# A change to a kernel

A Trainium2 kernel in raw Bass. Each change is traced through the code before it is run; then its result is given, and at the end why.

## The inputs

From the reference program:

~~~python
D_MODEL = 1024
BATCH = 1
SEQ = 256
DEPTH = 1
CTX_LEN = 256
GRID_W = 64
N_HEADS = 8
HEAD_DIM = 64
D_ATTN = N_HEADS * 2 * HEAD_DIM
D_HYENA = D_MODEL
SHORT_CONV = 3
FILTER_EMB = 33
FILTER_ORDER = 64
DECAY_TARGET = 1e-2
FAST_DECAY_PCT = 0.3
SLOW_DECAY_PCT = 1.5
D_FF = 2816
ROPE_THETA = 10000.0
Q_BLOCK = 128
N_MOD = 9
N_PROJ = 3 * D_HYENA + 3 * D_ATTN + 2 * D_MODEL
SPLITS = (3 * D_HYENA, 3 * D_HYENA + D_ATTN, 3 * D_HYENA + 2 * D_ATTN, 3 * D_HYENA + 3 * D_ATTN)
EPS = 1e-6
RWKV_HEAD = 64
RWKV_HEADS = 8
RWKV_DIM = RWKV_HEADS * RWKV_HEAD
W_LORA = 64
A_LORA = 64
G_LORA = 128
DECAY_SCALE = math.exp(-0.5)
LNX_EPS = 64e-5
ATT_HEADS = 8
ATT_KV_HEADS = 2
ATT_HEAD = 64
ATT_DIM = ATT_HEADS * ATT_HEAD
KV_DIM = ATT_KV_HEADS * ATT_HEAD
WINDOW = 128
BLOCK = 128
NEG_INF = -1e30
N_EXPERTS = 16
CAPACITY_FACTOR = 2
EXPERT_FF = 1024
NORM_EPS = 1e-6
RWKV_COLS = 3 * RWKV_DIM + G_LORA + 2 * W_LORA + 2 * A_LORA
_drawn_inputs = setup_inputs
def setup_inputs(seed=0):
    out = dict(first_inputs(seed))
    for name, value in second_inputs(seed + 1).items():
        if name != "x":
            out[name + "_2"] = value
    return out
def setup_inputs(seed=0):
    import zlib
    import numpy as np
    out = dict(_drawn_inputs(seed))
    spreads = {}
    factors = {'norm_g': 3.218,
     'hy_conv_b': 47.46,
     'filt_b1': 5.152,
     'filt_b2': 4.894,
     'filt_b3': 3.166,
     'filt_freq': 8.0,
     'lambda_q1': 5.025,
     'lambda_k1': 7.134,
     'subln_g': 92.349,
     'w_up_f_2': 3.54,
     'w_up_b_2': 3.886,
     'k_k_2': 200.0,
     'ln_x_b_2': 7.825,
     'attn_sink_2': 14.864,
     'a_up_f_2': 2.703,
     'a_up_b_2': 2.935,
     'k_a_2': 3.783,
     'ln_x_w_2': 2.955}
    for name, (base, spread) in spreads.items():
        noise = np.random.default_rng([zlib.crc32(name.encode()), seed]).standard_normal(out[name].shape)
        drawn = base * np.exp(spread * noise) if base else spread * noise
        out[name] = jnp.asarray(drawn.astype(out[name].dtype))
    for name, factor in factors.items():
        out[name] = (out[name] * factor).astype(out[name].dtype)
    return out
~~~

## The kernel

This version passes the check below. Parts that the changes do not touch are left out, as marked.

~~~python
import math
import numpy as np
import concourse.bass as bass
from concourse import mybir
from contextlib import ExitStack
P = 128
D = 1024
T = 256
KD = D // P
D_FF = 2816
FT = D_FF // P
N_MOD = 9
# ... lines 13 to 34 left out
H = P // 2
Q = P // 4
N_LEV = 6
# ... lines 38 to 89 left out
    i, q_ = at
    return a * q_ + b if i is None else i * (4 * a) + (a * (2 + q_) + b)
def set_count(at, a, b=0):
    i, q_ = at
# ... lines 94 to 110 left out
def turned_back(s, lv, d):
    return 4 * ((N_LEV - 1) * s + lv - 1) + 2 * d + 2
# ... lines 113 to 116 left out
def constants():
# ... lines 118 to 169 left out
    for flip in (False, True):
        for lv in range(N_LEV):
            m = 1 << lv
            a, b = (u, s) if flip else (s, u)
            full = (a // (2 * m) == b // (2 * m)) & (a // m % 2 == 0) & (b // m % 2 == 1)
            lev.append(np.concatenate([full[:H, :H], full[H:, H:]], axis=0))
# ... lines 176 to 178 left out
    eye2 = np.concatenate([np.eye(H), np.eye(H)], axis=0)
# ... lines 180 to 182 left out
N_MASKS = 2 * 4 * P + 2 * N_LEV * H + H + 2 * T
# ... lines 184 to 275 left out
def build(nc, dram, out_dram):
# ... lines 277 to 280 left out
    mult, add, sub, mx_op, mn_op = ALU.mult, ALU.add, ALU.subtract, ALU.max, ALU.min
    ds = bass.ds
    ctx = ExitStack()
    with ctx:
# ... lines 285 to 403 left out
        level = masks[:, 1024:1024 + 2 * N_LEV * H].rearrange("p (l n) -> p l n", n=H)
        eye2 = masks[:, 1024 + 2 * N_LEV * H:1024 + 2 * N_LEV * H + H]
# ... lines 406 to 428 left out
        AM = page(19, 8192, 512)
        XT = page(4, 1024, H)
        EB = page(4.5, 1024, H)
        Vtok = page(5, 1024, 512)
        wkv = page(5.5, 1024, 256)
        Xw = page(10, 1024, H)
        NL = page(10.5, 1024, H)
        Pw = page(11, 1024, H)
        AD = page(14.5, 1024, H)
# ... lines 438 to 569 left out
        x_init = sem("x_init")
        x_first = sem("x_first")
        xt_ready = sem("xt_ready")
        nl_ready = sem("nl_ready")
        ad_ready = sem("ad_ready")
# ... lines 575 to 610 left out
        def evacuated(eng, stage, b, k):
            eng.wait_ge(evac[b], FILLS[stage][b] + k + 1)
# ... lines 613 to 615 left out
            def do(self, ins):
                self.n += 1
                ins.then_inc(self.s, 1)
            def settle(self):
                self.eng.wait_ge(self.s, self.n)
# ... lines 621 to 654 left out
        def _(sp):
# ... lines 656 to 730 left out
            for n, (lo, hi) in enumerate(((0, 4), (4, 6), (6, 7), (7, 8))):
                o = slice(lo * D, hi * D)
# ... lines 733 to 742 left out
        def _(pool):
# ... lines 744 to 761 left out
            pool.wait_ge(slab_loaded[0], 16)
            nc.gpsimd.tensor_tensor(in_s1[0], w[:, 8:12, :], w[:, 12:16, :], add).then_inc(ws_ready, 1)
            pool.wait_ge(ws_ready, 1)
            nc.gpsimd.tensor_tensor(in_s2[0], in_s1[0], w[:, 0:4, :], sub).then_inc(ws_ready, 1)
            nc.gpsimd.tensor_tensor(w[:, 8:12, :], w[:, 0:4, :], w[:, 8:12, :], sub).then_inc(ws_ready, 1)
            pool.wait_ge(ws_ready, 2)
            nc.gpsimd.tensor_tensor(in_s4[0], w[:, 4:8, :], in_s2[0], sub).then_inc(ws_ready, 1)
            sum_squares(2, T)
            sum_squares(4, T)
            pool.wait_ge(h_ready, 3 * KD)
            nc.gpsimd.tensor_tensor(kv_t1, kv_t3, h1[:, 0:4, 0:T], sub).then_inc(ht_ready, 1)
            nc.gpsimd.tensor_tensor(kv_t3, h1[:, 4:8, T:2 * T], kv_t3, sub).then_inc(ht_ready, 1)
            pool.wait_ge(ht_ready, 7)
            nc.gpsimd.tensor_tensor(kv_t2, h1[:, 4:8, T:2 * T], kv_t1, sub).then_inc(ht_ready, 1)
            pool.wait_ge(ht_ready, 9)
            nc.gpsimd.tensor_tensor(kv_t4, h1[:, 4:8, 0:T], kv_t2, sub).then_inc(ht_ready, 1)
            for n in range(8):
                slab, s, made = SLAB0["k"] + n, n % 2, 4 * FT + 4 * n
                w0, w1, w2, w3 = kv_blocks(n)
                pool.wait_ge(slab_loaded[slab % RING], 16 * (slab // RING + 1))
                if n > 1:
                    pool.wait_ge(ws_used, FT + n - 1)
                nc.gpsimd.tensor_tensor(kv_s1[s], w2, w3, add).then_inc(ws_ready, 1)
                pool.wait_ge(ws_ready, made + 1)
                nc.gpsimd.tensor_tensor(kv_s2[s], kv_s1[s], w0, sub).then_inc(ws_ready, 1)
                nc.gpsimd.tensor_tensor(w2, w0, w2, sub).then_inc(ws_ready, 1)
                pool.wait_ge(ws_ready, made + 2)
                nc.gpsimd.tensor_tensor(kv_s4[s], w1, kv_s2[s], sub).then_inc(ws_ready, 1)
            pool.wait_ge(y_ready, 4)
            t1, t2, t3, t4 = (gate_tok[:, 4 * n:4 * n + 4, :] for n in range(4))
            first, second = slice(0, P), slice(P, T)
            nc.gpsimd.tensor_tensor(t1, h1[:, 0:4, second], h1[:, 0:4, first], sub).then_inc(tt_ready, 1)
            nc.gpsimd.tensor_tensor(t3, h1[:, 4:8, second], h1[:, 0:4, second], sub).then_inc(tt_ready, 1)
            pool.wait_ge(tt_ready, 1)
            nc.gpsimd.tensor_tensor(t2, h1[:, 4:8, second], t1, sub).then_inc(tt_ready, 1)
            pool.wait_ge(tt_ready, 3)
            nc.gpsimd.tensor_tensor(t4, h1[:, 4:8, first], t2, sub).then_inc(tt_ready, 1)
            for r in (6, 8, 10, 12):
                sum_squares(r, P)
            kd256 = page(4, 2048, 256)
            pool.wait_ge(mu_ready, 1)
            for n in range(4, 8):
                evacuated(pool, "lora", *lora_at(n))
            for d in range(2):
                for j in range(4):
                    nc.gpsimd.tensor_scalar(kd256[:, 4 * d + j, :], iclr[:, 4 * d + j, :], c("ka", j), tiny[:, 28 + j:29 + j],
                                            mult, add).then_inc(kd_scaled, 1)
            pool.wait_ge(kkr_ready, 1)
            for d in range(2):
                pool.wait_ge(kd_scaled, 4 * d + 4)
                nc.gpsimd.tensor_tensor(kd256[:, 4 * d:4 * d + 4, :], kd256[:, 4 * d:4 * d + 4, :], US[:, US_K:US_K + 4, :], mult)\
                    .then_inc(kd_ready, 1)
            pool.wait_ge(keys_ready, 1)
            nc.gpsimd.memset(page(19, 2048), 0.0).then_inc(am_zero, 1)
            pool.wait_ge(keys_ready, 2)
            nc.gpsimd.memset(page(21, 4096), 0.0).then_inc(am_zero, 1)
            pool.wait_ge(keys_ready, 3)
            nc.gpsimd.memset(page(20, 2048), 0.0).then_inc(am_zero, 1)
            nc.gpsimd.tensor_tensor(rkk, kd256[:, 0:4, :], kd256[:, 4:8, :], add).then_inc(rk_step, 1)
            pool.wait_ge(rk_step, 1)
            for j in range(4):
                nc.gpsimd.tensor_scalar(rkk[:, j, :], rkk[:, j, :], c("rk", j), None, mult).then_inc(rk_step, 1)
# ... lines 824 to 830 stand in the diff
                    pool.wait_ge(ad_ready, 2 * s + d + 1)
                    nc.gpsimd.tensor_tensor(NL[:, u8, :], AD[:, u8, :],
                                            level[:, N_LEV * d:N_LEV * d + 1, :].to_broadcast([P, 8, H]), mult)\
                        .then_inc(nl_ready, 1)
                for lv in range(1, N_LEV):
                    for d in range(2):
# ... lines 837 to 842 stand in the diff
                                                level[:, N_LEV * d + lv:N_LEV * d + lv + 1, :].to_broadcast([P, 8, H]),
                                                mult).then_inc(nl_ready, 1)
            pool.wait_ge(router_in, 16)
            nc.gpsimd.tensor_tensor(router_v, router_v, c("nffn", 0, 8).unsqueeze(2).to_broadcast([P, KD, N_EXP]), mult)\
                .then_inc(router_ready, 1)
            got(pool, "batt", 7, 0)
            nc.gpsimd.tensor_tensor(gdiag, ident.unsqueeze(1).to_broadcast([P, KD, P]),
                                    c("nffn", 0, 8).unsqueeze(2).to_broadcast([P, KD, P]), mult).then_inc(router_ready, 1)
            sum_squares(13, P, KD - 1)
            sum_squares(14, P, KD - 1)
            evacuated(pool, "moe", 2, 3 * N_GROUPS + 1)
            pool.wait_ge(fin_scaled, 2)
            nc.gpsimd.tensor_tensor(outb[:, 0:2, :], outb[:, 0:2, :], sd[:, 0:T].unsqueeze(1).to_broadcast([P, 2, T]), mult)\
                .then_inc(out_pool, 1)
        @block.tensor
        def _(pe):
            mm = nc.tensor.matmul
            st = Stream(pe, slab_loaded, slab_started, ring, RING)
            def product(out, k_tiles, rhs, last_sem=None, norm=None, arrived=None):
                for k in range(k_tiles):
                    if norm is not None:
                        pe.wait_ge(h_ready, KD * norm + k + 1)
                    if arrived is not None:
                        arrived(k)
                    w, first = st.block()
                    ins = mm(out, lhsT=w, rhs=rhs(k), start=k == 0, stop=k == k_tiles - 1)
                    if first:
                        ins.then_inc(slab_started, 1)
                if last_sem is not None:
                    ins.then_inc(last_sem, 1)
            def stat(r, j, n):
                ready, used, at = sums(r)
                pe.wait_ge(ready, KD * at + j + 1)
                if j == 0:
                    pe.wait_ge(evac[4], norm_fill(r))
                mm(ps[4][:, 0:n], lhsT=ones, rhs=square_slot(r, j, n), start=j == 0, stop=j == 7)\
                    .then_inc(used if j < 7 else full[4], 1)
            def stat_of_sum(r, n):
                pe.wait_ge(oacc_ready if r in OUT_SUMS else xacc_ready, sums(r)[2] + 1)
                if r:
                    pe.wait_ge(evac[4], norm_fill(r))
                mm(ps[4][:, 0:n], lhsT=ones, rhs=sum_slot(r, n), start=True, stop=True).then_inc(full[4], 1)
            def tiles(stage, count, k_tiles, rhs, n=T, norm=None, after=None):
                for t in range(count):
                    b = t % 4
                    take(pe, stage, b, t // 4)
                    product(ps[b][:, 0:n], k_tiles, rhs, full[b], norm if t == 0 else None)
                    if after:
                        after(t)
            def ada_sums(stage, k, kp):
                if kp == 0:
                    take(pe, stage, 7, k)
                pe.wait_ge(head_in[4 * k + kp], 16)
                slab = head_flat[4 * k + kp]
                for q_ in range(4):
                    half, par = q_ // 2, q_ % 2
                    ins = mm(ps[7][32 * q_:32 * q_ + 32, :], lhsT=cond_v[:, 2 * kp + par, :],
                             rhs=slab[:, par * D + half * 512:par * D + half * 512 + 512],
                             start=kp == 0, stop=kp == KD // 2 - 1)
                if kp == KD // 2 - 1:
                    ins.then_inc(full[7], 1)
            def ada_columns(stage, k, k_rows):
# ... lines 905 to 1366 left out
                if hi == KD:
                    ins.then_inc(full[b], 1)
            for s in range(2):
                for d in range(2):
                    ch = d if s == 0 else 1 - d
                    for j in range(4):
                        row = 8 * d + 2 * j + ch
                        for half, keys in enumerate((BT, KT)):
                            for par in range(2):
                                b, r0 = 2 * (j % 2) + par, 64 * par
                                if half == 0:
                                    take(pe, f"am{s}", b, 2 * d + j // 2)
                                ins = mm(ps[b][:, half * T:half * T + T], lhsT=keys[r0:r0 + 64, row, :],
                                         rhs=QQw[r0:r0 + 64, row, :], start=True, stop=True)
                                if half:
                                    ins.then_inc(full[b], 1)
                lo64, hi64 = slice(0, H), slice(H, P)
                if s == 0:
                    evacuated(pe, "toks", 5, 2)
                    evacuated(pe, "toks", 6, 2)
                    gate2(0, 0, 3)
                    for d in range(2):
                        take(pe, "wv0", 2 + 4 * d, 0)
                    for b in range(4):
                        evacuated(pe, "am0", b, 3)
                    for hd in range(HEADS):
                        for d, near in enumerate((lo64, hi64)):
                            mm(ps[2 + 4 * d][near, 64 * hd:64 * hd + 64], lhsT=AM[near, 8 * d + hd, 256 + near.start:256 + near.stop],
                               rhs=Vtok[near, d, 64 * hd:64 * hd + 64], start=True, stop=True)
                    for hd in range(HEADS):
                        for d, far in enumerate((hi64, lo64)):
                            ins = mm(ps[2 + 4 * d][far, 64 * hd:64 * hd + 64], lhsT=AM[:, 8 * d + hd, 256 + far.start:256 + far.stop],
                                     rhs=Vtok[:, d, 64 * hd:64 * hd + 64], start=True, stop=True)
                            if hd == HEADS - 1:
                                ins.then_inc(full[2 + 4 * d], 1)
                else:
                    for d in range(2):
                        evacuated(pe, "tail0", (1, 6)[d], 0)
                        for par in range(2):
                            take(pe, "wv1", 2 + 4 * d + par, 0)
                    for b in range(4):
                        evacuated(pe, "am1", b, 3)
                    for j in range(4):
                        for d in range(2):
                            for par in range(2):
                                hd = 2 * j + par
                                mm(ps[2 + 4 * d + par][:, 64 * j:64 * j + 64], lhsT=AM[:, 8 * d + hd, 256:384],
                                   rhs=Vtok[:, 1 - d, 64 * hd:64 * hd + 64], start=True, stop=False)
                        for d in range(2):
                            row = 8 * d + 2 * j + 1 - d
                            for par, r64 in enumerate((lo64, hi64)):
                                b = 2 + 4 * d + par
                                ins = mm(ps[b][:, 64 * j:64 * j + 64], lhsT=QQ[r64, 2 * row, :], rhs=state_v[r64, d, j, :],
                                         start=False, stop=True)
                                if j == 3:
                                    ins.then_inc(full[b], 1)
                def diagonal(out, d, lhs, rhs):
                    for hd in range(HEADS):
                        for q_ in range(2):
                            r64 = slice(H * q_, H * q_ + H)
                            ins = mm(out[r64, H * hd:H * hd + H], lhsT=lhs[r64, 8 * d + hd, :],
                                     rhs=rhs[r64, 8 * d + hd, :], start=True, stop=True)
                    return ins
                for lv in range(1, N_LEV):
                    for d in range(2):
                        b = 3 * d
                        pe.wait_ge(nl_ready, s * 2 * N_LEV + lv * 2 + d + 1)
                        if lv == 1:
                            pe.wait_ge(x_first, 2 * s + d + 1)
                        else:
                            evacuated(pe, f"inv{s}", (1, 5)[d], lv - 2)
                        take(pe, f"inv{s}", b, lv - 1)
                        diagonal(ps[b], d, NL, Xw).then_inc(full[b], 1)
                    for d in range(2):
                        b, bx = 3 * d, (1, 5)[d]
                        evacuated(pe, f"inv{s}", b, lv - 1)
                        if lv > 1:
                            pe.wait_ge(xt_ready, turned_back(s, lv - 1, d))
                        take(pe, f"inv{s}", bx, lv - 1)
                        diagonal(ps[bx], d, XT, Pw).then_inc(full[bx], 1)
                for d in range(2):
                    evacuated(pe, f"inv{s}", (1, 5)[d], 4)
                    take(pe, f"inv{s}", 3 * d, 5)
                for hd in range(HEADS):
                    for d in range(2):
                        r64, o64 = (lo64, hi64)[::1 - 2 * d]
                        ins = mm(ps[3 * d][o64, H * hd:H * hd + H], lhsT=AM[r64, 8 * d + hd, o64],
                                 rhs=Xw[r64, 8 * d + hd, :], start=True, stop=True)
                        if hd == HEADS - 1:
                            ins.then_inc(full[3 * d], 1)
                gate2(2 * s, 3 - 3 * s, 6 - 2 * s)
                for d in range(2):
                    evacuated(pe, f"inv{s}", 3 * d, 5)
                    pe.wait_ge(xt_ready, turned_back(s, N_LEV - 1, d))
                    take(pe, f"inv{s}", (2, 6)[d], 0)
                for hd in range(HEADS):
                    for d in range(2):
                        r64, o64 = (hi64, lo64)[::1 - 2 * d]
                        ins = mm(ps[(2, 6)[d]][o64, H * hd:H * hd + H], lhsT=Pw[r64, 8 * d + hd, :],
                                 rhs=XT[r64, 8 * d + hd, :], start=True, stop=True)
                        if hd == HEADS - 1:
                            ins.then_inc(full[(2, 6)[d]], 1)
                gate2(2 * s, 6 - 2 * s, KD - s)
                for d in range(2):
                    for b in (2 + 4 * d, 3 + 4 * d)[:1 + s]:
                        evacuated(pe, f"wv{s}", b, 0)
                    take(pe, f"tail{s}", 2 + d, 0)
                for hd in range(HEADS):
                    for d, near in enumerate((lo64, hi64)):
                        mm(ps[2 + d][near, 64 * hd:64 * hd + 64], lhsT=XT[near, 8 * d + hd, :], rhs=Wsb[d][near, hd, :],
                           start=True, stop=True)
                if s:
                    gate2(2, KD - 1, KD)
                gate2(2 * s + 1, 0, 3)
                for d in range(2):
                    evacuated(pe, f"inv{s}", (2, 6)[d], 0)
                for hd in range(HEADS):
                    for d, far in enumerate((hi64, lo64)):
                        ins = mm(ps[2 + d][far, 64 * hd:64 * hd + 64], lhsT=EB[:, 8 * d + hd, :], rhs=Wsb[d][:, hd, :],
                                 start=True, stop=True)
                        if hd == HEADS - 1:
                            ins.then_inc(full[2 + d], 1)
                gate2(2 * s + 1, 3)
                for d in range(2):
                    ch = d if s == 0 else 1 - d
                    evacuated(pe, f"tail{s}", 2 + d, 0)
                    take(pe, f"tail{s}", 5 * d, 0)
                    for j in range(4):
                        row = 8 * d + 2 * j + ch
                        heads = [(2 * j + par, ps[5 * d][64 * par:64 * par + 64, j * P:j * P + P]) for par in range(2)]
                        for hd, o in heads:
                            mm(o, lhsT=Vtok[:, ch, 64 * hd:64 * hd + 64], rhs=AM[:, 8 * d + hd, 384:512],
                               start=True, stop=False)
                        for hd, o in heads:
                            ins = mm(o, lhsT=nU[d][:, hd, :], rhs=AM[:, 8 * d + hd, 128:256], start=False, stop=s == 0)
                        if s:
                            for r64, (hd, o) in zip((lo64, hi64), heads):
                                ins = mm(o, lhsT=state_v[r64, d, j, :], rhs=QQ[r64, 2 * row + 1, :], start=False, stop=True)
# ... lines 1505 to 1804 left out
        def _(act):
# ... lines 1806 to 2034 left out
            for t in range(1, 3):
                leave("ffn2_out", 11, y3, t, P, P)
            root(10, P)
            for t in range(3, KD):
                leave("ffn2_out", 11, y3, t, P, P)
            root(11, P)
            x_squares(12, 5, P)
            root(12, P)
            act.wait_ge(mu_ready, 1)
            def lora_out(n):
                which, d, half = n // 4, n // 2 % 2, n % 2
                b, use = lora_at(n)
                got(act, "lora", b, use)
                for q_ in range(2):
                    j = 4 * d + 2 * half + q_
                    ins = A((sig256, iclr)[which][:, j, :], ps[b][:, q_ * T:q_ * T + T], ACT.Sigmoid,
                            bias=c(("w0", "a0")[which], j))
                ins.then_inc(evac[b], 1)
            def decays(d):
                act.wait_ge(logs_ready, d + 1)
                o = slice(8 * d, 8 * d + 8)
                inc = (D1, D2)[d]
                A(Eneg[:, o, :], inc[:, o, :], ACT.Exp, scale=DECAY_SCALE)
                A(Eexc[:, o, :], (D2, D1)[d][:, o, :], ACT.Exp, scale=(-DECAY_SCALE, DECAY_SCALE)[d])
                A(Einc[:, o, :], inc[:, o, :], ACT.Exp, scale=-DECAY_SCALE)
                A(scl[:, 4 * d:4 * d + 4], scl[:, 4 * d:4 * d + 4], ACT.Exp, scale=-DECAY_SCALE).then_inc(exps_ready, 1)
            for t in range(15):
                b, use = shift_at(t)
                got(act, "shift", b, use)
                A(US[:, t, :], ps[b][:, 0:T], ACT.Copy, scale=rt[:, 256 + t:257 + t]).then_inc(us_scaled, 1)
                if t == 6:
                    evacuated(act, "shift", 0, 0)
                    A(US[:, 0, :], US[:, 0, :], ACT.Tanh).then_inc(act_us, 1)
                    act.wait_ge(kkr_ready, 1)
                    A(gsq_kk, kkr_flat, ACT.Square).then_inc(kksq_ready, 1)
                elif t == 8:
                    act.wait_ge(ss_ready, 1)
                    A(nrm, nrm, ACT.Sqrt).then_inc(nrm_ready, 1)
                if 8 <= t < 12:
                    for n in range(2 * t - 16, 2 * t - 14):
                        lora_out(n)
                elif t >= 13:
                    decays(t - 13)
            for t in range(5):
                b = AQ_BANKS[t]
                got(act, "aq", b, 0)
                A(qa[:, t, :] if t < 4 else ka, ps[b][:, 0:T], ACT.Copy, scale=0.125 if t < 4 else 1.0).then_inc(evac[b], 1)
            act.wait_ge(keys_ready, 1)
            for k in range(3):
                if k == 2:
                    b = AQ_BANKS[5]
                    got(act, "aq", b, 0)
                    A(va, ps[b][:, 0:T].rearrange("p (k n) -> p k n", n=P), ACT.Copy).then_inc(evac[b], 1)
                for b in (5, 6):
                    got(act, "toks", b, k)
                    dst = Vtok[:, b - 5, :] if k == 0 else toks[:, 2 * (k - 1) + b - 5, :]
                    A(dst, ps[b][:, :], ACT.Copy).then_inc(evac[b], 1)
            evacuated(act, "shift", *shift_at(14))
            A(US[:, US_G, :], US[:, US_G, :], ACT.Sigmoid).then_inc(g_ready, 1)
            def gate2(t):
                stage, b, k = gate2_at(t)
                got(act, stage, b, k)
                A((gates2_kept if t < 2 else gates2)[:, t, :], ps[b][:, 0:T], ACT.Copy).then_inc(evac[b], 1)
            for s in range(2):
                if s:
                    act.wait_ge(nl_ready, 2 * N_LEV)
                for d in range(2):
                    for b in range(4):
                        evacuated(act, f"am{s}", b, 2 * d + 1)
                    for q_ in range(2):
                        r64, u8 = slice(H * q_, H * q_ + H), slice(8 * d, 8 * d + 8)
                        ins = A(AD[r64, u8, :], AM[r64, u8, H * q_:H * q_ + H], ACT.Copy)
                    ins.then_inc(ad_ready, 1)
                for d in range(2):
                    if s:
                        got(act, "tail0", 2 + d, 0)
                    for par in range(1 + s):
                        b = 2 + 4 * d + par
                        got(act, f"wv{s}", b, 0)
                        if s:
                            dst, src = Wsb[d].rearrange("p (j r) n -> p j r n", r=2)[:, :, par, :], ps[b][:, 0:256].rearrange("p (j n) -> p j n", n=64)
                        else:
                            dst, src = Wsb[d], ps[b][:, :].rearrange("p (h n) -> p h n", n=64)
                        A(dst, src, ACT.Copy).then_inc(evac[b], 1)
                for use in range(N_LEV - 1):
                    for d in range(2):
                        got(act, f"inv{s}", 3 * d, use)
                        A(Pw[:, 8 * d:8 * d + 8, :], ps[3 * d][:, :].rearrange("p (i n) -> p i n", n=H), ACT.Copy)\
                            .then_inc(evac[3 * d], 1)
                for d in range(2):
                    far = (slice(H, P), slice(0, H))[d]
                    got(act, f"inv{s}", 3 * d, 5)
                    A(Pw[far, 8 * d:8 * d + 8, :], ps[3 * d][far, :].rearrange("p (i n) -> p i n", n=H), ACT.Copy)\
                        .then_inc(evac[3 * d], 1)
                for d in range(2):
                    near, far = (slice(0, H), slice(H, P))[::1 - 2 * d]
                    if s:
                        got(act, "tail0", 2 + d, 0)
                    act.wait_ge(xt_ready, turned_back(s, N_LEV - 1, d))
                    A(EB[far, 8 * d:8 * d + 8, :], XT[far, 8 * d:8 * d + 8, :], ACT.Copy)
                    got(act, f"inv{s}", (2, 6)[d], 0)
                    A(EB[near, 8 * d:8 * d + 8, :], ps[(2, 6)[d]][near, :].rearrange("p (i n) -> p i n", n=H), ACT.Copy,
                      scale=-1.0).then_inc(evac[(2, 6)[d]], 1)
                gate2(2 * s)
                got(act, f"tail{s}", 2, 0)
                A(nU[0], ps[2][:, :].rearrange("p (h n) -> p h n", n=64), ACT.Copy, scale=-1.0).then_inc(evac[2], 1)
                gate2(2 * s + 1)
            for i in range(2):
                got(act, "gn", 2 + i, 0)
                A(g_out[:, i * 512:i * 512 + 512], ps[2 + i][:, :], ACT.Copy).then_inc(evac[2 + i], 1)
            for i in range(2):
                evacuated(act, "gn", i, 0)
            A(gsq, dev, ACT.Square).then_inc(gsq_ready, 1)
            for i in range(2):
                got(act, "gn", 5 + i, 1)
                A(gsd[:, i * 512:i * 512 + 512], ps[5 + i][:, :], ACT.Sqrt, bias=eps[:, 1:2], scale=1.0 / 64)\
                    .then_inc(evac[5 + i], 1)
            def band_exps(n):
                act.wait_ge(nm_ready, HEADS + n + 1)
                o, head = 2 * (n % 2), n // 2 + 4 * (n % 2)
                for qb in range(2):
                    A(bp[:, o + qb, :], bs[:, o + qb, :], ACT.Exp, bias=tiny[:, 16 + o + qb:17 + o + qb],
                      accum_out=tiny[:, 20 + o + qb:21 + o + qb])
                A(tiny[:, 24 + o:26 + o], tiny[:, 16 + o:18 + o], ACT.Exp, bias=c("sink", head)).then_inc(es_ready, 1)
            band_exps(0)
            for n in range(HEADS):
                if n + 1 < HEADS:
                    band_exps(n + 1)
                gate2(min(2 * n, HEADS - 4 + n) + 4)
                b = 5 + n % 2
                got(act, "batt", b, n // 2)
# ... lines 2166 to 2203 left out
            def group(i, last=False):
                for half in range(2):
                    o = slice(half * 512, half * 512 + 512)
# ... lines 2207 to 2248 left out
        def _(dve):
# ... lines 2250 to 2311 left out
            def weight_sums(at, slab):
# ... lines 2313 to 2320 left out
                tt_(in_s2[s], in_s1[s], w[:, 0:4, :], sub).then_inc(ws_ready, 1)
                tt_(w[:, 8:12, :], w[:, 0:4, :], w[:, 8:12, :], sub).then_inc(ws_ready, 1)
                dve.wait_ge(ws_ready, pair_count(at, 4, 2))
                tt_(in_s4[s], w[:, 4:8, :], in_s2[s], sub).then_inc(ws_ready, 1)
# ... lines 2325 to 2329 left out
            for n in range(3):
                if n == 2:
                    dve.wait_ge(w4_in, 16)
                    for m, op in enumerate((add, sub)):
# ... lines 2334 to 2341 left out
                do(ts_(k1, k1, ROUND, None, sub))
# ... lines 2343 to 2351 left out
            for n in range(8):
                half, tt, part = n // 4, n // 2 % 2, n % 2
                o = slice(half * 512, half * 512 + 512)
# ... lines 2355 to 2359 left out
            def ada_columns(stage, k, m):
                got(dve, stage, 6, k)
                tt_(mods[:, :].rearrange("p (m h j r) -> p m j h r", m=N_MOD, h=2, r=2)[:, m, :, :, :],
                    ps[6][:, 0:16].rearrange("p (m j h r) -> p m j h r", m=1, h=2, r=2),
                    c("b_ada", 0, 72).rearrange("p (m h j) -> p m j h", m=N_MOD, h=2)[:, m, :, :].unsqueeze(4)
                    .to_broadcast([P, 1, 4, 2, 2]), add).then_inc(evac[6], 1)
            ada_sums("ada_head", 0)
            ada_columns("ada_head", 0, slice(0, 1))
# ... lines 2368 to 2370 left out
            ada_columns("ada_head", 1, slice(1, 2))
# ... lines 2372 to 2383 left out
            tt_(in_t1, h1[:, 0:4, T:2 * T], h1[:, 0:4, 0:T], sub).then_inc(ht_ready, 1)
            dve.wait_ge(ht_ready, 1)
            for n in range(2):
                tt_(in_t2[n], h1[:, 4 + 2 * n:6 + 2 * n, T:2 * T], in_t1[:, 2 * n:2 * n + 2, :], sub).then_inc(ht_ready, 1)
            tt_(h1[:, 0:4, T:2 * T], h1[:, 4:8, T:2 * T], h1[:, 0:4, T:2 * T], sub).then_inc(ht_ready, 1)
            dve.wait_ge(ht_ready, 3)
            for n in range(2):
                tt_(in_t4[:, 2 * n:2 * n + 2, :], h1[:, 4 + 2 * n:6 + 2 * n, 0:T], in_t2[n], sub).then_inc(ht_ready, 1)
# ... lines 2392 to 2401 left out
            def ada_bias(i, turn=0):
                first, n = i * ADA_TURN + (turn * ADA_TURN + N_HEAD_MODS * KD), ADA_TURN
                dve.wait_ge(ada_used, i * (ADA_TURN + 1) + (ADA_TURN + 1) * (turn + 1))
                tt_(mods[:, ds(first * 2, 2 * n)].rearrange("p (j r) -> p j r", r=2),
                    ada_acc[:, 0:2 * n].rearrange("p (j r) -> p j r", r=2),
                    col_sb[:, ds(first + COL0["b_ada"], n)].unsqueeze(2).to_broadcast([P, n, 2]), add).then_inc(ada_used, 1)
            def hid_at(at):
                return slice(at[1], at[1] + 1) if at[0] is None else ds(at[0] * 4 + (2 + at[1]), 1)
# ... lines 2410 to 2419 left out
            def in_gate_second(at):
# ... lines 2421 to 2425 left out
                tt_(in_up[s], in_up[s], ps[c_][:, T:2 * T].unsqueeze(1).to_broadcast([P, 2, T]), add).then_inc(evac[c_], 1)
# ... lines 2427 to 2449 left out
            def token_sums():
                t1, t2, t3, t4 = (tok_t[:, 4 * n:4 * n + 4, :] for n in range(4))
                dve.wait_ge(h_ready, KD * 5)
                tt_(t1, h[:, 0:4, P:T], h[:, 0:4, 0:P], sub).then_inc(tt_ready, 1)
                tt_(t3, h[:, 4:8, P:T], h[:, 0:4, P:T], sub).then_inc(tt_ready, 1)
                dve.wait_ge(tt_ready, 6)
                tt_(t2, h[:, 4:8, P:T], t1, sub).then_inc(tt_ready, 1)
                dve.wait_ge(tt_ready, 7)
                tt_(t4, h[:, 4:8, 0:P], t2, sub).then_inc(tt_ready, 1)
            def step_sums(w, step, s, sums):
# ... lines 2460 to 2462 left out
                tt_(s2[s], s1[s], w[:, 0:4, :], sub).then_inc(sv_ready, 1)
                tt_(w[:, 8:12, :], w[:, 0:4, :], w[:, 8:12, :], sub).then_inc(sv_ready, 1)
                dve.wait_ge(sv_ready, step + 2)
                tt_(s4[s], w[:, 4:8, :], s2[s], sub).then_inc(sv_ready, 1)
# ... lines 2467 to 2477 left out
            def join_first(stage, use, done, s, p1):
                a, v = TWO_SETS[s][0], sv_sum[s]
                dve.wait_ge(sv_copied, done)
                tt_(v[:, :, 0, :], ps[a][:, P:3 * P].rearrange("p (a n) -> p a n", n=P), p1[s].to_broadcast([P, 2, P]), add)\
# ... lines 2482 to 2484 left out
            def join_second(stage, use, done, s):
# ... lines 2486 to 2490 left out
                tt_(v[:, 1, :, :], v[:, 1, :, :], ps[b][:, P:2 * P].unsqueeze(1).to_broadcast([P, 2, P]), add).then_inc(sv_seventh, 1)
# ... lines 2492 to 2637 left out
            for i in range(4):
                j, half = i // 2, i % 2
                o = slice(half * 512, half * 512 + 512)
# ... lines 2641 to 2652 left out
                do(tt_(Y[:, j, o], Y[:, j, o], rt, sub))
# ... lines 2654 to 2674 left out
            do(stt(tiny[:, 4:5], tiny[:, 3:4], LAM_INIT, tiny[:, 2:3], sub, sub))
# ... lines 2676 to 2791 left out
            def decay_logs(d):
                settle()
                o = slice(8 * d, 8 * d + 8)
                do(tt_(D1[:, o, :], cum[:, o, :], cum[:, o, 63:64].to_broadcast([P, 8, P]), sub))
                cv = cum[:, o, :].rearrange("p (j c) n -> p j c n", c=2)
                sv = scl[:, 4 * d:4 * d + 4]
                do(tt_(sv, cv[:, :, 0, 127], cv[:, :, 0, 63], sub))
                settle()
                do(tt_(sv, sv, cv[:, :, 1, 63], add))
                if d == 0:
                    ins = tt_(D2[:, o, :], D1[:, o, :], sig[:, o, :], sub)
                else:
                    ins = tt_(D2[:, o, :], sig[:, o, :], D1[:, o, :], sub)
                ins.then_inc(logs_ready, 1)
            for t in range(15):
                shifted(t)
                if t == 5:
                    kk_scaled()
                elif t == 7:
                    kk_sums()
                elif t == 9:
                    dve.wait_ge(nrm_ready, 1)
                    do(V.reciprocal(nrm, nrm))
                elif t == 11:
                    decay_sums(0)
                elif t == 12:
                    decay_logs(0)
                elif t == 13:
                    decay_sums(1)
                elif t == 14:
                    decay_logs(1)
            do(tt_(kkn256, kkr, nrm.rearrange("p (j n) -> p j n", n=T), mult))
            settle()
            r_rows = page(8, 15 * 256, P)[:, 2 * US_R:2 * US_R + 8, :]
            QQv = QQ.rearrange("p (a w) n -> p a w n", w=2)
            for n in range(4, 8):
                evacuated(dve, "lora", *lora_at(n))
            halves = [slice(8 * d, 8 * d + 8) for d in range(2)]
            for o in halves:
                do(tt_(BT[:, o, :], kkn, iclr128[:, o, :], mult))
            settle()
            for d, o in enumerate(halves):
                dve.wait_ge(exps_ready, d + 1)
                do(tt_(BT[:, o, :], BT[:, o, :], Eneg[:, o, :], mult))
            dve.wait_ge(kd_ready, 2)
            do(tt_(KT[:, 0:8, :], kdir[:, 0:8, :], Eneg[:, 0:8, :], mult))
            settle()
            tt_(KT[:, 8:16, :], kdir[:, 8:16, :], Eneg[:, 8:16, :], mult).then_inc(keys_ready, 1)
            do(tt_(QQv[:, 0:8, 0, :], kkn, Eexc[:, 0:8, :], mult))
            settle()
            tt_(QQv[:, 8:16, 0, :], kkn, Eexc[:, 8:16, :], mult).then_inc(keys_ready, 1)
            do(tt_(QQv[:, 0:8, 1, :], r_rows, Einc[:, 0:8, :], mult))
            settle()
            dve.wait_ge(keys_ready, 2)
            tt_(QQv[:, 8:16, 1, :], r_rows, Einc[:, 8:16, :], mult).then_inc(keys_ready, 1)
            dve.wait_ge(am_zero, 3)
            dve.wait_ge(masks_in, 48)
            keep_bits = keep.bitcast(mybir.dt.uint32)
            for s in range(2):
                for d in range(2):
                    for hd in range(HEADS):
                        j, par = hd // 2, hd % 2
                        b = 2 * (j % 2) + par
                        got(dve, f"am{s}", b, 2 * d + j // 2)
                        V.copy_predicated(AM[:, 8 * d + hd, :], keep_bits[:, d, :], ps[b][:, :]).then_inc(evac[b], 1)
# ... lines 2857 to 2868 stand in the diff
                    for d in range(2):
                        u8, bx = slice(8 * d, 8 * d + 8), (1, 5)[d]
                        if lv == 1:
                            dve.wait_ge(x_first, 2 * s + d + 1)
                        got(dve, f"inv{s}", bx, lv - 1)
                        tt_(Xw[:, u8, :], Xw[:, u8, :], ps[bx][:, :].rearrange("p (i n) -> p i n", n=H), sub).then_inc(evac[bx], 1)
                        evacuated(dve, f"inv{s}", bx, lv - 1)
                        if lv < N_LEV - 1:
                            V.transpose(XT[:, u8, :], Xw[:, u8, :]).then_inc(xt_ready, 2)
                            continue
                        o_row, i_row = (0, Q)[::1 - 2 * d]
                        for r0 in (0, H):
                            V.transpose(XT[r0 + o_row:r0 + o_row + Q, u8, i_row:i_row + Q], Xw[r0 + i_row:r0 + i_row + Q, u8, o_row:o_row + Q])\
                                .then_inc(xt_ready, 1)
                got(dve, f"tail{s}", 3, 0)
                ts_(nU[1], ps[3][:, :].rearrange("p (h n) -> p h n", n=64), -1.0, None, mult).then_inc(evac[3], 1)
                for d in range(2):
                    ch = d if s == 0 else 1 - d
                    w_c = wkv[:, :, ch * P:ch * P + P]
                    y_ps = ps[5 * d][:, :].rearrange("p (j n) -> p j n", n=P)
                    got(dve, f"tail{s}", 5 * d, 0)
                    if s == 0:
                        b = 5 * d + 1
                        V.tensor_copy(w_c, y_ps).then_inc(evac[5 * d], 1)
                        got(dve, "tail0", b, 0)
                        tt_(state_v[:, d, :, :], ps[b][:, 0:256].rearrange("p (j n) -> p j n", n=64),
                            scl[:, 4 * d:4 * d + 4].unsqueeze(2).to_broadcast([P, 4, 64]), mult).then_inc(evac[b], 1)
                    else:
                        evacuated(dve, "tail0", 5 - 5 * d, 0)
                        tt_(w_c, w_c, y_ps, add).then_inc(evac[5 * d], 1)
            wkv_flat = page(5.5, 1024)
            evacuated(dve, "tail1", 0, 0)
            evacuated(dve, "tail1", 5, 0)
            for i in range(2):
                o = slice(i * 512, i * 512 + 512)
                got(dve, "gn", i, 0)
                stt(dev[:, o], ps[i][:, :], -1.0 / 64, wkv_flat[:, o], mult, add).then_inc(evac[i], 1)
            US_flat = page(8, 15 * 256)
            for i in range(2):
                got(dve, "gn", 5 + i, 0)
                tt_(bonus[:, i * 512:i * 512 + 512], ps[5 + i][:, :],
                    US_flat[:, US_V * T + i * 512:US_V * T + i * 512 + 512], mult).then_inc(evac[5 + i], 1)
            def heads_out(step):
                o = slice(step % 2 * 512, step % 2 * 512 + 512)
                if step < 2:
                    evacuated(dve, "gn", 5 + step, 1)
                    do(V.reciprocal(gsd[:, o], gsd[:, o]))
                elif step < 4:
                    settle()
                    do(tt_(dev[:, o], dev[:, o], gsd[:, o], mult))
                elif step == 4:
                    settle()
                    for j in range(4):
                        do(ts_(dev[:, j * T:j * T + T], dev[:, j * T:j * T + T], c("lnw", j), c("lnb", j), mult, add))
                elif step == 5:
                    evacuated(dve, "gn", 5, 0)
                    evacuated(dve, "gn", 6, 0)
                    settle()
                    do(tt_(dev, dev, bonus, add))
                elif step == 6:
                    for i in range(2):
                        evacuated(dve, "gn", 2 + i, 0)
                    settle()
# ... lines 2932 to 2996 left out
            E16 = slice(0, N_EXP)
# ... lines 2998 to 3014 left out
            for lo, hi in ((0, GROUP), (GROUP, N_EXP)):
                for tt in range(2):
                    ins = tt_(per_expert[tt][:, lo:hi, :], iota.unsqueeze(1).to_broadcast([P, hi - lo, CAP]),
                              ps[2][:, tt * N_EXP + lo:tt * N_EXP + hi].unsqueeze(2).to_broadcast([P, hi - lo, CAP]),
# ... lines 3019 to 3027 left out
            def group(i, last=False):
                for tt in range(2):
                    ins = tt_(OHW_g[:, tt, :].rearrange("p (e r) -> p e r", r=CAP), per_expert[tt][:, ds(i * GROUP, GROUP), :],
                              aff[:, tt, ds(i * GROUP, GROUP)].unsqueeze(2).to_broadcast([P, GROUP, CAP]), mult)
                ins.then_inc(group_choice, 1)
                for half in range(2):
                    o = slice(half * 512, half * 512 + 512)
# ... lines 3035 to 3061 left out
            for q_ in range(1, 4):
                dve.wait_ge(fin_scaled, 2 * q_ + 2)
                tt_(outb[:, 2 * q_:2 * q_ + 2, :], outb[:, 2 * q_:2 * q_ + 2, :],
                    ps[1][:, 0:T].unsqueeze(1).to_broadcast([P, 2, T]), mult).then_inc(out_ready, 1)
# ... lines 3066 to 3077 left out
~~~

## The check

Each version is built for the chip and then run in the instruction-level simulator with its race detector on. The run must end, and the outputs must be finite and agree with the reference within bounds. A version can fail by a data race, a semaphore race, a deadlock, NaN or inf, wrong values, a read of memory that it has not written, or a refusal by the build. The simulator fills memory that was never written with NaN and refuses most reads of bytes that still belong to an earlier tile.

## Change 1, to the kernel above

~~~diff
--- before.py
+++ after.py
@@ -824,7 +824,7 @@
             pool.wait_ge(rk_step, 5)
             nc.gpsimd.tensor_tensor(rkk, rkk, US[:, US_R:US_R + 4, :], mult).then_inc(rk_step, 1)
             for s in range(2):
-                for d in range(2):
+                for d in range(1 + s):
                     u8 = slice(8 * d, 8 * d + 8)
                     if s:
                         got(pool, "inv0", 3 * d, 4)
@@ -837,6 +837,7 @@
                         u8 = slice(8 * d, 8 * d + 8)
                         if lv == 1:
                             pool.wait_ge(x_init, 2 * s + d + 1)
+                            pool.wait_ge(ad_ready, 2 * s + d + 1)
                         else:
                             got(pool, f"inv{s}", 3 * d, lv - 2)
                         nc.gpsimd.tensor_tensor(NL[:, u8, :], AD[:, u8, :],
@@ -2857,12 +2858,20 @@
                 eye8 = eye2.unsqueeze(1).to_broadcast([P, 8, H])
                 dve.wait_ge(rk_step, 1)
                 for d in range(2):
+                    u8 = slice(8 * d, 8 * d + 8)
+                    if d > s:
+                        for b in range(4):
+                            evacuated(dve, "am0", b, 3)
+                        for q_ in range(2):
+                            r64 = slice(H * q_, H * q_ + H)
+                            ins = tt_(NL[r64, u8, :], AM[r64, u8, H * q_:H * q_ + H],
+                                      level[r64, N_LEV * d:N_LEV * d + 1, :].to_broadcast([H, 8, H]), mult)
+                        ins.then_inc(nl_ready, 1)
+                        dve.wait_ge(nl_ready, 2)
                     dve.wait_ge(nl_ready, s * 2 * N_LEV + d + 1)
                     if s:
                         got(dve, "tail0", 2 + d, 0)
-                    tt_(XT[:, 8 * d:8 * d + 8, :], eye8, NL[:, 8 * d:8 * d + 8, :], sub).then_inc(x_init, 1)
-                for d in range(2):
-                    u8 = slice(8 * d, 8 * d + 8)
+                    tt_(XT[:, u8, :], eye8, NL[:, u8, :], sub).then_inc(x_init, 1)
                     dve.wait_ge(x_init, 2 * s + d + 1)
                     V.transpose(Xw[:, u8, :], XT[:, u8, :]).then_inc(x_first, 1)
                 for lv in range(1, N_LEV):
~~~

### Trace

1. The hunks in order.
 - Hunk 1 (Pool): `for d in range(2)` becomes `range(1 + s)`, so at s=0 Pool builds the level-0 `NL` only for d=0. It touches `NL`, `AD`, `ad_ready` and `nl_ready`.
 - Hunk 2 (Pool): at lv=1, `pool.wait_ge(ad_ready, 2 * s + d + 1)` is added.
 - Hunk 3 (DVE): at s=0, d=1, DVE waits for `evac` of banks 0 to 3. It then writes `NL[r64, 8:16, :]` in two halves from `AM` and `level`, increments `nl_ready` once and waits for 2. The two d loops (XT subtraction, Xw transpose) become one loop. It touches `NL`, `AM`, `level`, `XT`, `Xw`, `nl_ready`, `x_init` and `x_first`.

2. Totals of `nl_ready`. Before, at s=0, Pool made 2 increments at level 0 and 5*2 at levels 1 to 5, which is 12. Now Pool makes 1 + 10 and DVE makes 1, again 12. At s=1, `d > s` never holds, and Pool makes 2 + 10, so the final value is 24. ACT's `act.wait_ge(nl_ready, 2 * N_LEV)` needs all twelve, so it still means what it meant. The totals close.

3. Operands of the new DVE instruction. For q_=0 the slice is partitions 0 to 63 and AM columns 0 to 63; for q_=1 it is partitions 64 to 127 and columns 64 to 127. Output and inputs are all [64, 8, 64], and `level[r64, 0:1, :]` or `level[r64, 6:7, :]` broadcasts to that. With d=1 the row is `N_LEV * d` = 6, as Pool used. Both SBUF inputs start in the same quadrant (0 or 64), so the quadrant rule of the Trainium skill's VectorE page is kept.

4. Are the bytes of AM written when DVE reads them? `copy_predicated(AM[:, 8 * d + hd, :], ...)` increments `evac[b]`, and the last use for s=0 is 2*1+1 = 3. The added `evacuated(dve, "am0", b, 3)` for b=0..3 waits for those on each bank. ACT only copied the same diagonal blocks from AM to AD, so the values equal the ones Pool would have multiplied. `level` lies in `masks`, and DVE already passed `dve.wait_ge(masks_in, 48)`. The data source is sound.

5. Can DVE write the NL page that early? DVE at d=0 passes `dve.wait_ge(nl_ready, 1)`, so Pool's first write on that page is complete, as are all things Pool waited for before it. Rows 8:16 have no reader at s=0 until PE's lv=1. This closes for the destination.

6. Now the order around `nl_ready` at s=0.
 Pool: wait `ad_ready` >= 1, level-0 NL for d=0, increment, value 1. Then it enters lv=1, d=0: `pool.wait_ge(x_init, 1)`, `pool.wait_ge(ad_ready, 1)`, level-1 NL for d=0, increment.
 DVE: wait `nl_ready` >= 1; XT subtraction for d=0, `x_init` = 1; wait for it; transpose, `x_first` = 1. Then at d=1: the evac waits, two halves of NL, an increment, `dve.wait_ge(nl_ready, 2)`.
 Does anything keep Pool's level-1 increment behind DVE's increment? Pool's lv=1, d=0 needs only x_init=1, which DVE raises before it starts on d=1. The added `ad_ready` wait is already 1. No line orders the two, so the second increment of `nl_ready` may be Pool's level-1 one or DVE's level-0 one.

7. Consequence at DVE. `dve.wait_ge(nl_ready, 2)` is meant to cover DVE's own NL write of rows 8:16. With Pool's increment first, the value is 2 while DVE's halves may be in flight. The following `dve.wait_ge(nl_ready, s * 2 * N_LEV + d + 1)` also asks for 2 and adds nothing. Then `tt_(XT[:, u8, :], eye8, NL[:, u8, :], sub)` reads rows 8:16. The VectorE page states that the DRAIN does not make a same-engine read-after-write safe without a semaphore, so this read is also exposed as a data race.
 Timing: after x_init=1 Pool has one operation of 512 elements per partition, while DVE has a transpose of 512 and two half-partition operations of 512 each. Pool's increment may well land first, but either arrival is allowed.

8. The original did not have this: Pool alone made increments 1, 2, 3 in queue order, with both level-0 writes before its lv=1 wait. There a wait for 2 could be met by one pair only. Removing d=1 from Pool's first loop removes that ordering, and hunk 2's wait concerns `AD`, not `nl_ready`.

9. Other waits on the counter. PE at lv=1, d=0 waits for 3, meant as Pool level 0, DVE level 0 and Pool level 1 d=0. Pool's lv=1, d=1 needs x_init=2, which DVE raises behind the weak wait of step 7, so even that threshold rests partly on DVE's queue. From lv=2 on, Pool's `got(pool, "inv0", 3 * d, lv - 2)` follows PE matmuls, and the counts are regular again.

10. Does hunk 2 leave AD covered? Pool at lv=1, d=1 reads `AD[:, 8:16, :]` and now waits for `ad_ready` >= 2, which ACT raises after its d=1 copies. At s=1 the wait is redundant with level 0. This closes.

11. Deadlock? At s=0, DVE d=1 needs am0 evacuations it made itself. Pool lv=1, d=0 needs x_init=1, which DVE made earlier. Pool lv=1, d=1 needs x_init=2, which follows once `nl_ready` reaches 2 by either increment. At s=1, DVE d=0 now issues its transpose before d=1's `got(dve, "tail0", 3, 0)`; that fill comes from PE work of s=0 and does not depend on it. No cycle appears.

12. Merged loops: `V.transpose(Xw d=0)` before the XT subtraction of d=1 touches disjoint u8 rows. At s=1 the `Xw` rows of s=0 were last read by PE's inv0 work, and for d=0 `got(dve, "tail0", 2, 0)` follows it on PE for both directions. This closes.

13. Weighing. Space, operands, totals and values hold, and no hang is seen. The fault present on every schedule is the wait for `nl_ready` >= 2 on DVE, which unordered increments from Pool and DVE can meet. The unprotected NL read on DVE follows from it and comes later. A detector should name the semaphore race first, with a data race as the second candidate. The numbers would likely still be right if the run were left to finish.

Verdict before the run: it fails with a semaphore race (chance of passing: 4 in 100).

### Result

The version failed with a semaphore race.

~~~text
SemaphoreRace: DVE (I-10679) waits for semaphore $239 nl_ready >= 2, which can be met by Pool (I-540) (incremented it to 2) and also by DVE (I-10677) (incremented it to 3): on hardware the wait may pass after either.
~~~

## Trying a fix

Steps 6 and 7 found it: Pool (I-540) is the level-1 product for d=0, DVE (I-10677) the second half of the level-0 `NL`; either can raise `nl_ready` ($239) to 2. Pool must wait for 2 before any level-1 increment.

~~~diff
--- before.py
+++ after.py
@@ -838,4 +838,5 @@
                         if lv == 1:
                             pool.wait_ge(x_init, 2 * s + d + 1)
+                            pool.wait_ge(nl_ready, s * 2 * N_LEV + 2)
                             pool.wait_ge(ad_ready, 2 * s + d + 1)
                         else:
~~~

At s=0 only Pool's d=0 product and DVE's d=1 product can make 2, so Pool's third increment now follows both that DVE counts. At s=1 the threshold is 14, which Pool reaches in its own level-0 loop. DVE reaches its increment through waits that need no level-1 product, so no cycle arises, and the total stays 12 per s. The remaining risk is an ordering of the `NL` or `AM` pages resting on left-out lines. Chance of passing: 90 in 100.

The patched version passed the check.

The run confirms that the added wait removes the message and brings no other fault in the check; the patched version was not run on a chip. It cures the race and gives up the overlap of Pool's level-1, d=0 product with DVE's level-0 halves. "Pool's third increment" is wrong: it is Pool's second, the counter's third. Nor is "must" strict: a count of DVE's own, through `do` and `settle()`, was another place, with the `nl_ready` thresholds recounted.

## Why change 1 failed

An increment that a wait did not count is safe when it is ordered after the wait or after the increments counted. Before the change Pool made both level-0 increments first, in queue order.

Chip harm is unclear. The skill's VectorE model holds an instruction whose SBUF input starts in another quadrant than the last one read: the second half starts at partition 64, the subtraction at 0, so it would start after both halves.

The trace in hindsight. The forecast was right, and by the real cause: step 6 found that Pool's level-1 increment may come before DVE's, exactly the order that the message prints.

Step 5 is false in "Rows 8:16 have no reader at s=0 until PE's lv=1": DVE's `tt_(XT[:, u8, :], eye8, NL[:, u8, :], sub)` reads them first, at d=1, as step 7 itself uses.

Step 7's second fault, the NL read as a data race, is not shown by the run. It also left out the held rule for start quadrants 2 and then 0. In the patched version the wait for 2 does count DVE's own increment, so it covers that read. The recounts of 12 and 24 in step 2 and of 3 in step 9 hold. The result leaves the likely-right numbers of step 13 open.

To carry over. When one producer of a shared counting semaphore moves to another engine, list every increment that can be made before each wait and check whether the old engine's next increment can overtake the moved one. Where it can, it is enough that the old engine's next increment is ordered after the moved one or after each wait that counts the moved one but not that next increment, or that the moved work is waited for on a count of its own and the thresholds of all other waiters are recounted.
